# A change to a kernel

A Trainium2 kernel in raw Bass. Each change is traced through the code before it is run; then its result is given, and at the end why.

## The inputs

From the reference program:

~~~python
D_MODEL = 1024
BATCH = 1
SEQ = 128
DEPTH = 1
DEC_BATCH = 1
DEC_SEQ = 512
PAST_LEN = 256
GRID_W = 64
GLA_HEADS = 4
GLA_DK = 64
GLA_DV = 128
GLA_QK = GLA_HEADS * GLA_DK
GLA_V = GLA_HEADS * GLA_DV
GLA_LOWRANK = 16
GLA_GATE_NORM = 16.0
GLA_CHUNK = 64
NA_HEADS = 8
NA_HD = 64
NA_W = NA_HEADS * NA_HD
NA_WIN_ROWS = 8
NA_WIN_COLS = 16
D_FF = 2816
CONV_W = 3
EPS = 1e-6
Q_BLOCK = 128
IN_SIZES = (GLA_QK, GLA_QK, GLA_V, GLA_V, GLA_LOWRANK, GLA_LOWRANK, NA_W, NA_W, NA_W, D_MODEL, D_MODEL)
D_IN = sum(IN_SIZES)
kernel_name = 'hybrid_gla_natten_prefix_dit_step'
_drawn_inputs = setup_inputs
def setup_inputs(seed: int = 0) -> dict:
    key = jax.random.key(seed)
    ks = jax.random.split(key, 28)
    nrm = lambda kk, shape, s=1.0: jax.random.normal(kk, shape, jnp.float32) * s
    gain = lambda kk, shape: 1.0 + 0.02 * jax.random.normal(kk, shape, jnp.float32)
    L = DEPTH
    return {
        'x_prompt': nrm(ks[0], (BATCH, SEQ, D_MODEL)),
        'x_sample': nrm(ks[1], (DEC_BATCH, DEC_SEQ, D_MODEL)),
        'c': nrm(ks[2], (DEC_BATCH, D_MODEL)),
        'cache_na_k': nrm(ks[3], (DEC_BATCH, L, PAST_LEN, NA_HEADS, NA_HD)),
        'cache_na_v': nrm(ks[4], (DEC_BATCH, L, PAST_LEN, NA_HEADS, NA_HD)),
        'state_gla_fwd': nrm(ks[5], (DEC_BATCH, L, GLA_HEADS, GLA_DK, GLA_DV), 2.0),
        'state_gla_bwd': nrm(ks[6], (DEC_BATCH, L, GLA_HEADS, GLA_DK, GLA_DV), 2.0),
        'c_ctx': nrm(ks[7], (D_MODEL,)),
        'w_ada': nrm(ks[8], (L, D_MODEL, 6 * D_MODEL), 0.3 * D_MODEL ** -0.5),
        'b_ada': nrm(ks[9], (L, 6 * D_MODEL), 0.02),
        'g_norm_mix': gain(ks[10], (L, D_MODEL)),
        'w_in': nrm(ks[11], (L, D_MODEL, D_IN), D_MODEL ** -0.5),
        'w_alpha_fwd': nrm(ks[12], (L, GLA_LOWRANK, GLA_QK), GLA_LOWRANK ** -0.5),
        'b_alpha_fwd': nrm(ks[13], (L, GLA_QK), 0.1),
        'w_alpha_bwd': nrm(ks[14], (L, GLA_LOWRANK, GLA_QK), GLA_LOWRANK ** -0.5),
        'b_alpha_bwd': nrm(ks[15], (L, GLA_QK), 0.1),
        'g_gla_norm': gain(ks[16], (L, GLA_DV)),
        'g_q_norm': gain(ks[17], (L, NA_HD)),
        'g_k_norm': gain(ks[18], (L, NA_HD)),
        'rpb': nrm(ks[19], (L, NA_HEADS, 2 * NA_WIN_ROWS - 1, 2 * NA_WIN_COLS - 1), 0.1),
        'w_gla_o': nrm(ks[20], (L, GLA_V, D_MODEL), GLA_V ** -0.5),
        'w_na_o': nrm(ks[21], (L, NA_W, D_MODEL), NA_W ** -0.5),
        'w_out': nrm(ks[22], (L, D_MODEL, D_MODEL), D_MODEL ** -0.5),
        'g_norm_ffn': gain(ks[23], (L, D_MODEL)),
        'w_up': nrm(ks[24], (L, D_MODEL, 2 * D_FF), D_MODEL ** -0.5),
        'w_conv': nrm(ks[25], (L, CONV_W, 2 * D_FF), CONV_W ** -0.5),
        'b_conv': nrm(ks[26], (L, 2 * D_FF), 0.02),
        'w_down': nrm(ks[27], (L, D_FF, D_MODEL), D_FF ** -0.5),
    }
def setup_inputs(seed=0):
    import zlib
    import numpy as np
    out = dict(_drawn_inputs(seed))
    spreads = {}
    factors = {'cache_na_k': 8.0,
     'cache_na_v': 7.984,
     'state_gla_fwd': 8.0,
     'state_gla_bwd': 8.0,
     'g_gla_norm': 37.787,
     'g_q_norm': 8.0,
     'g_k_norm': 8.049,
     'rpb': 8.0,
     'w_na_o': 2.776,
     'g_norm_ffn': 8.0,
     'b_conv': 8.0}
    for name, (base, spread) in spreads.items():
        noise = np.random.default_rng([zlib.crc32(name.encode()), seed]).standard_normal(out[name].shape)
        drawn = base * np.exp(spread * noise) if base else spread * noise
        out[name] = __import__('jax').numpy.asarray(drawn.astype(out[name].dtype))
    for name, factor in factors.items():
        out[name] = (out[name] * factor).astype(out[name].dtype)
    return out
~~~

## The kernel

This version passes the check below. Parts that the changes do not touch are left out, as marked.

~~~python
from contextlib import ExitStack
import concourse.bass as bass
from concourse import mybir
P = 128
F32 = mybir.dt.float32
F32R = mybir.dt.float32r
U8 = mybir.dt.uint8
I32 = mybir.dt.int32
ACT = mybir.ActivationFunctionType
ALU = mybir.AluOpType
AX = mybir.AxisListType
D = 1024
NK = D // P
SAMPLE, CONTEXT = 512, 128
TOK = SAMPLE + CONTEXT
NT = TOK // P
HALF = TOK // 2
BANK = 512
PAST = 256
GH, DK, DV = 4, 64, 128
NH, HD = 8, 64
GRID_W, ROWS = 64, 8
GC = 16
WR, WC = 8, 16
D_FF = 2816
NF = D_FF // P
EPS = 1e-6
MASKED = -8e30
IN_Z = 1536
IN_NA, IN_MGLA, IN_MNA = 1568, 3104, 4128
C_Z = 0
C_GLA = 1
C_NA = C_GLA + 12
C_MG = C_NA + 12
C_POST = C_MG + 8
C_OUT = C_POST + 16
C_UP = C_OUT + 8
C_DOWN = C_UP + 2 * NF
DOWN_K = [8, 7, 7]
ADA_FIRST = 16
ADA_SLOTS = 6
ADA_HI = 4
ADA_LAG = 2
ADA_REST = 48 - ADA_FIRST
# ... lines 45 to 47 left out
KEYS = [(0, 2, 384), (0, 3, 0), (1, 3, 0), (2, 2, 640)]
N_LEVEL = 8
def hybrid_dit_step(nc, x_prompt, x_sample, c, cache_k, cache_v, state_f, state_b, c_ctx, w_ada, b_ada,
# ... lines 51 to 53 left out
    with ExitStack() as ctx:
        base = 16512
        def at(name, offset, shape, dt=F32):
            return nc.alloc_sbuf_tensor_at(name, [P] + list(shape), dt, offset=base + offset)
        def sem(name):
            return ctx.enter_context(nc.semaphore(name))
        ident = at("ident", 0, [P])
# ... lines 61 to 63 left out
        mod = at("mod", 3072, [48, 2])
        a1 = at("a1", 3456, [NK, 2])
        a2 = at("a2", 3456, [NK, 2])
# ... lines 67 to 70 left out
        RAW = 3712
# ... lines 72 to 74 left out
        H = RAW + 24576
        h_hi = at("h_hi", H, [NK, TOK], F32R)
        h_lo = at("h_lo", H + 20480, [NK, TOK], F32R)
        R = H + 40960
# ... lines 79 to 83 left out
        xT = at("xT", R + 107616, [NK, TOK])
        x_sq = at("x_sq", R + 87136, [2, TOK])
        rstd = at("rstd", R + 92256, [TOK])
        h_t = at("h_t", R + 94816, [TOK])
        h_f = at("h_f", R + 97376, [2, TOK])
        cond_sig = at("cond_sig", R + 102496, [2 * NK])
        cond = at("cond", R + 102560, [2, NK])
        rpb_rows = at("rpb_rows", R + 0, [NH, ROWS, 31])
# ... lines 92 to 105 left out
        Y = at("Y", R + 87040, [4, NT, P + 1])
        U = at("U", R + 97376, [12, TOK])
        A = at("A", R + 107616, [2, NT, 2, P])
        kt = at("kt", R + 97376, [2, NT, 256])
        S = at("S", R + 87040, [2, 4, 2, DV])
# ... lines 111 to 125 left out
        bias = at("bias", R + 88064, [2, 896])
# ... lines 127 to 146 left out
        zeros = at("zeros", R + 67584, [HALF])
        x2 = at("x2", R + 123008, [NK, TOK])
        rstd2 = at("rstd2", R + 0, [TOK])
        h2_t = at("h2_t", R + 2560, [TOK])
        h2_f = at("h2_f", R + 5120, [2, TOK])
        ua = at("ua", R + 0, [TOK + 3])
        ug = at("ug", R + 2592, [TOK + 3])
        ca = at("ca", R + 5184, [TOK + 1])
# ... lines 155 to 157 left out
        yT = at("yT", R + 0, [2, TOK])
        y_tok = at("y_tok", R + 5120, [2, NT, P])
        PJ = ctx.enter_context(nc.psum_tensor("PJ", [P, 4 * BANK], F32))
        PA = ctx.enter_context(nc.psum_tensor("PA", [P, 4 * BANK], F32))
        def halves(ps, pair):
            return ps[:, pair * 2 * BANK:(pair + 1) * 2 * BANK].rearrange("p (b n) -> p b n", b=2)[:, :, 0:HALF]
        def by_half(t):
            return t.rearrange("p (b n) -> p b n", b=2)
# ... lines 166 to 173 left out
        hi_done, lo_done, slot_freed = sem("hi_done"), sem("lo_done"), sem("slot_freed")
# ... lines 175 to 177 left out
        xt_ps, xt_cp, xt_sq, xt_st = sem("xt_ps"), sem("xt_cp"), sem("xt_sq"), sem("xt_st")
        kct_ps, kct_cp = sem("kct_ps"), sem("kct_cp")
        rows_set, mod_ps, mod_set, a1_set = sem("rows_set"), sem("mod_ps"), sem("mod_set"), sem("a1_set")
        rs_ln, rs_done = sem("rs_ln"), sem("rs_done")
        ht_set, hf_set, hhi_set, hlo_set = sem("ht_set"), sem("hf_set"), sem("hhi_set"), sem("hlo_set")
        bias8_set = sem("bias8_set")
        tile_ready, tile_freed = sem("tile_ready"), sem("tile_freed")
        la_ps, la_abs, la_exp, la_ln, la_min, la_sub, la_sum = (sem(n) for n in (
# ... lines 186 to 207 left out
        xc_in = [sem("xc_in0"), sem("xc_in1")]
        out_ps, xc_ps, xc_cp, x2_set, x2_sqd, x2_st, zero_set = (sem(n) for n in (
            "out_ps", "xc_ps", "xc_cp", "x2_set", "x2_sqd", "x2_st", "zero_set"))
        rs2_ln, rs2_done, h2t_set, h2f_set, h2hi_set, h2lo_set, pad_set = (sem(n) for n in (
            "rs2_ln", "rs2_done", "h2t_set", "h2f_set", "h2hi_set", "h2lo_set", "pad_set"))
        up_ps, ua_set, ug_set, ca_step, cg_step, silu_set, prod_set, acthi_set, actlo_set = (sem(n) for n in (
            "up_ps", "ua_set", "ug_set", "ca_step", "cg_step", "silu_set", "prod_set", "acthi_set", "actlo_set"))
        dn_ps, y_set, yt_ps, y_cp, y_stored = (sem(n) for n in ("dn_ps", "y_set", "yt_ps", "y_cp", "y_stored"))
        w_in_v = w_in[0].rearrange("(k p) n -> p k n", p=P)
        w_ada_v = w_ada[0].rearrange("(k p) n -> p k n", p=P)
        w_go_v = w_gla_o[0].rearrange("(k p) n -> p k n", p=P)
# ... lines 219 to 223 left out
        ys_v = y_sample[0].rearrange("(t p) d -> p t d", p=P)
# ... lines 225 to 227 left out
            def chunk(slot, n, src, col, free, k=8, src2=None):
                if free is not None:
                    sp.wait_ge(lo_done, free)
                    sp.sem_inc(slot_freed, 1)
                if src2 is None:
                    sp.dma_start(wraw[:, slot, 0:4, :], src[:, n:n + 4, bass.ds(col, P)]).then_inc(raw_in[slot], 16)
                    sp.dma_start(wraw[:, slot, 4:k, :], src[:, n + 4:n + k, bass.ds(col, P)]).then_inc(raw_in[slot], 16)
                else:
                    sp.dma_start(wraw[:, slot, 0:4, :], src[:, 0:4, bass.ds(col, P)]).then_inc(raw_in[slot], 16)
                    sp.dma_start(wraw[:, slot, 4:8, :], src2[:, 0:4, bass.ds(col, P)]).then_inc(raw_in[slot], 16)
            def ada_piece(at_, q):
                return w_ada_v[:, 2 * q:2 * q + 2, at_:at_ + 4 * P] if isinstance(at_, int) else \
                    w_ada_v[:, 2 * q:2 * q + 2, bass.ds(at_, 4 * P)]
# ... lines 241 to 262 left out
            def ada_rest_piece(a, at_):
                sp.dma_start(ada_rest[:, a, :, :], ada_piece(at_, a)).then_inc(ada2_in[a], 16)
# ... lines 265 to 296 left out
            def lo(slot, ready, k=8):
                pool.wait_ge(hi_done, ready)
                pool.tensor_tensor(wlo[:, slot, 0:k, :], wraw[:, slot, 0:k, :],
                                   whi[:, slot, 0:k, :].bitcast(F32), ALU.subtract).then_inc(lo_done, 1)
# ... lines 301 to 349 left out
        def _(pe):
            def project(slot, ready, hi, lo, ps, pair, k0=0, k1=8, w0=0, start=True, stop=True, done=None):
                if ready is not None:
                    pe.wait_ge(lo_done, ready)
                for k in range(k0, k1):
                    for b in range(2):
                        out = ps[:, (2 * pair + b) * BANK:(2 * pair + b) * BANK + HALF]
                        tok = slice(b * HALF, (b + 1) * HALF)
                        pe.matmul(out, whi[:, slot, w0 + k, :], hi(k)[:, tok], start=start and k == k0, stop=False)
                        pe.matmul(out, whi[:, slot, w0 + k, :], lo(k)[:, tok], start=False, stop=False)
                    for b in range(2):
                        out = ps[:, (2 * pair + b) * BANK:(2 * pair + b) * BANK + HALF]
                        tok = slice(b * HALF, (b + 1) * HALF)
                        mm = pe.matmul(out, wlo[:, slot, w0 + k, :], hi(k)[:, tok], start=False, stop=stop and k == k1 - 1)
                if done is not None:
                    mm.then_inc(done, 1)
# ... lines 366 to 372 left out
            def x_stats(f):
                pe.wait_ge(xt_sq, f + 1)
                for b in range(2):
                    mm = pe.matmul(PJ[:, b * BANK:b * BANK + HALF], ones[:, :], x_sq[:, f % 2, b * HALF:(b + 1) * HALF],
                                   start=f == 0, stop=f == NK - 1)
                mm.then_inc(xt_st, 1)
            def modulation(out, w_hi, w_lo, q):
                for k in range(2):
                    pe.matmul(out, cond4[:, 2 * q + k, :], w_hi[:, k, :], start=q == 0 and k == 0, stop=False)
                    mm = pe.matmul(out, cond4[:, 2 * q + k, :], w_lo[:, k, :], start=False, stop=q == 3 and k == 1)
                return mm
            for f in range(NK + ADA_LAG):
                if f < NK:
                    if f == 1:
                        pe.wait_ge(cvec_done, 1)
                    if f >= 2:
                        pe.wait_ge(xt_cp, f - 1)
                    for t in range(NT):
                        tr = pe.transpose(PA[:, (f % 2) * 1024 + t * P:(f % 2) * 1024 + (t + 1) * P],
                                          x_rows[:, t, f * P:(f + 1) * P], ident[:, :])
                    tr.then_inc(xt_ps, 1)
                if 1 <= f <= NK:
                    x_stats(f - 1)
                if f >= ADA_LAG:
                    if f == ADA_LAG:
                        pe.wait_ge(cond_done, 3)
                    for a in (2 * (f - ADA_LAG), 2 * (f - ADA_LAG) + 1):
                        pe.wait_ge(ada_lod, a + 1)
                        if a % 4 == 0 and a >= 8:
                            pe.wait_ge(rows_set, a // 4 - 1)
# ... lines 403 to 440 left out
            def next_bank():
                n = bank_seq[0]
                bank_seq[0] += 1
                if n >= 4:
                    pe.wait_ge(lv_cp, n - 3)
                return (n % 4) * BANK
            def v_rows():
                pe.wait_ge(tile_freed, 9)
                pe.wait_ge(la_abs, 4)
                pe.wait_ge(la_min, 4)
                for t in range(NT):
                    at_ = next_bank()
                    for f in range(4):
                        tr = pe.transpose(PA[:, at_ + f * P:at_ + (f + 1) * P], U[:, 4 + f, t * P:(t + 1) * P], ident[:, :])
                    tr.then_inc(vt_ps, 1)
            def level(n):
                w = n % 2
                pe.wait_ge(lv_set, n + 1)
                for r in range(2):
                    for t0 in (0, 2, 4):
                        at_ = next_bank()
                        for t in range(t0, min(t0 + 2, NT)):
                            for dt in range(2):
                                o = at_ + ((t - t0) * 2 + dt) * P
                                mm = pe.matmul(PA[:, o:o + P], lvl[64 * r:64 * r + 64, w, 2 + dt, t * P:(t + 1) * P],
                                               lvl[64 * r:64 * r + 64, w, dt, t * P:(t + 1) * P], start=True, stop=True)
                        mm.then_inc(lv_ps, 1)
            def key_rows():
                for d in range(2):
                    pe.wait_ge(lv_set, N_LEVEL + d + 1)
                    for t0 in (0, 2, 4):
                        at_ = next_bank()
                        for t in range(t0, min(t0 + 2, NT)):
                            for dt in range(2):
                                o = at_ + ((t - t0) * 2 + dt) * P
                                tr = pe.transpose(PA[:, o:o + P], lvl[:, d, 2 + dt, t * P:(t + 1) * P], ident[:, :])
                        tr.then_inc(kt_ps, 1)
# ... lines 478 to 612 left out
            def rest(j, pieces_):
                for a in pieces_:
                    pe.wait_ge(ada2_lod, j * 4 + (a + 1))
                    modulation(PA[0:4, 1024:1536], ada_rest_hi[:, a % 2], ada_rest_lo[:, a], a).then_inc(ada2_used, 1)
# ... lines 617 to 630 left out
                mm.then_inc(ada2_ps, 1)
            pe.wait_ge(mixlo_set, NK)
            pe.wait_ge(ada2_cp, NK)
            pe.wait_ge(zero_set, 2)
            for b in range(2):
                pe.matmul(PA[:, (2 + b) * BANK:(2 + b) * BANK + HALF], ones[:, :], zeros[:, :], start=True, stop=False)
            def x2_stats(slot, stop):
                for b in range(2):
                    mm = pe.matmul(PA[:, (2 + b) * BANK:(2 + b) * BANK + HALF], ones[:, :],
                                   x2_sq[:, slot, b * HALF:(b + 1) * HALF], start=False, stop=stop)
                mm.then_inc(x2_st, 1)
            mh = lambda k: mix_hi[:, k, :]
            ml = lambda k: mix_lo[:, k, :]
            with pe.Fori(0, 4) as i:
                for b in range(2):
                    if b == 0:
                        pe.wait_ge(x2_set, i * 2)
                    project((b + 1) % 2, i * 2 + (C_OUT + b + 1), mh, ml, PJ, b, done=out_ps)
                    pe.wait_ge(xc_in[b], i * 32 + 32)
                    pe.wait_ge(xc_cp, i * 2 + b)
# ... lines 651 to 654 left out
                    x2_stats((b + 1) % 2, False)
            pe.wait_ge(x2_sqd, NK)
            x2_stats(1, True)
            pe.wait_ge(h2lo_set, NK)
            with pe.Fori(0, NF) as j:
                pe.wait_ge(ua_set, j)
                project(1, j * 2 + (C_UP + 1), hh, hl, PJ, 0, done=up_ps)
                pe.wait_ge(ug_set, j)
                project(0, j * 2 + (C_UP + 2), hh, hl, PJ, 1, done=up_ps)
            pe.wait_ge(actlo_set, NF)
            with pe.Fori(0, 4) as i:
                for b in range(2):
                    pe.wait_ge(y_set, i * 2)
                    k0 = 0
                    for q in range(3):
                        n = 3 * b + q
                        project((n + 1) % 2, i * 6 + (C_DOWN + n + 1), lambda k, k0=k0: act_hi[:, k0 + k, :],
                                lambda k, k0=k0: act_lo[:, k0 + k, :], PJ, b, k1=DOWN_K[q],
                                start=q == 0, stop=q == 2, done=dn_ps)
                        k0 += DOWN_K[q]
                        if n == 3:
                            pe.wait_ge(y_set, i * 2 + 1)
                            pe.wait_ge(y_cp, i * 2)
                            for t in range(NT):
                                tr = pe.transpose(PA[:, t * P:(t + 1) * P], yT[:, 0, t * P:(t + 1) * P], ident[:, :])
                            tr.then_inc(yt_ps, 1)
                pe.wait_ge(y_set, i * 2 + 2)
                for t in range(NT):
                    tr = pe.transpose(PA[:, 1024 + t * P:1024 + (t + 1) * P], yT[:, 1, t * P:(t + 1) * P], ident[:, :])
                tr.then_inc(yt_ps, 1)
        def level_view(x, w):
            return lvl[:, x[0], 2 * x[1]:2 * x[1] + 2, :].rearrange("p d (t a b c) -> p (d t a) b c", t=NT, b=2, c=w)
        def y_view(d):
            return Y[:, 2 * d:2 * d + 2, :, :].rearrange("p d t n -> p (d t) n")
        @block.scalar
        def _(act):
            def on_constant():
                act.wait_ge(const_set, 4)
            def hi(slot, loaded):
                act.wait_ge(raw_in[slot], loaded * 32)
                act.activation(whi[:, slot, :, :], wraw[:, slot, :, :], ACT.Copy).then_inc(hi_done, 1)
            conv = w_conv[0].rearrange("t (r n) -> t r n", n=P)
            act.dma_start(vec_rows[V_C:V_C + 8, 1, :], c[0].rearrange("(r n) -> r n", n=P)).then_inc(cvec_in, 16)
            act.dma_start(vec_rows[V_CCTX:V_CCTX + 8, 1, :], c_ctx.rearrange("(r n) -> r n", n=P)).then_inc(cvec_in, 16)
            act.dma_start(pick[0:4, :], tables[0:4, 1280:1282]).then_inc(tab_in, 16)
# ... lines 700 to 707 left out
            act.activation(cond_sig[:, :], vec[:, 1, V_C:V_C + 16], ACT.Sigmoid).then_inc(cond_sg, 1)
            act.wait_ge(const_set, 4)
            for f in range(NK + ADA_LAG):
                if f < NK:
                    act.wait_ge(xt_cp, f + 1)
                    if f >= 2:
                        act.wait_ge(xt_st, f - 1)
                    act.activation(x_sq[:, f % 2, :], xT[:, f, :], ACT.Square).then_inc(xt_sq, 1)
                if f >= ADA_LAG:
                    for a in (2 * (f - ADA_LAG), 2 * (f - ADA_LAG) + 1):
                        act.wait_ge(ada_in[a % ADA_SLOTS], 16 * (a // ADA_SLOTS + 1))
                        if a >= ADA_HI:
                            act.wait_ge(ada_used, a - ADA_HI + 1)
                        act.activation(ada_hi[:, a % ADA_HI], ada_first[:, a % ADA_SLOTS], ACT.Copy).then_inc(ada_hid, 1)
            act.wait_ge(xt_st, NK)
            act.activation(by_half(rstd[:, :]), halves(PJ, 0), ACT.Ln, bias=eps[:, :], scale=1.0 / D).then_inc(rs_ln, 1)
            act.wait_ge(rs_ln, 1)
            act.activation(rstd[:, :], rstd[:, :], ACT.Exp, scale=-0.5).then_inc(rs_done, 1)
            act.wait_ge(kct_ps, 1)
            act.activation(kcT[:, :, :].rearrange("p a b -> p (a b)"), PA[:, 0:1024], ACT.Copy).then_inc(kct_cp, 1)
            act.wait_ge(rpb_moved, 16 * GC)
            act.dma_start(window[:, :], tables[:, 384:384 + 896]).then_inc(mask_in, 16)
            act.dma_start(level_mask[:, :, :].bitcast(I32), level_masks).then_inc(mask_in, 16)
            hi(0, 1)
            for k in range(NK):
                act.wait_ge(hf_set, k + 1)
                act.activation(h_hi[:, k, :], h_f[:, k % 2, :], ACT.Copy).then_inc(hhi_set, 1)
            hi(1, 1)
            act.wait_ge(bias8_set, 1)
            act.wait_ge(tile_ready, 1)
# ... lines 738 to 790 left out
            def gla_square(hd):
                act.activation(og_sq[:, hd % 2, :], oT[:, hd, :], ACT.Square).then_inc(og_sqd, 1)
# ... lines 793 to 854 left out
            def rest_hi(j, a):
                act.wait_ge(ada2_in[a], j * 16 + 16)
                act.wait_ge(ada2_used, j * 4 + max(a - 1, 0))
                act.activation(ada_rest_hi[:, a % 2], ada_rest[:, a], ACT.Copy).then_inc(ada2_hid, 1)
# ... lines 859 to 872 left out
            with act.Fori(0, 4) as i:
                for b in range(2):
                    act.wait_ge(out_ps, i * 2 + (b + 1))
                    hi((b + 1) % 2, i + (26 + b))
                    on_constant()
                    act.wait_ge(xc_ps, i * 2 + (b + 1))
                    act.activation(x2[:, bass.ds(i * 2 + b, 1), :], PA[:, 0:TOK].unsqueeze(1), ACT.Copy).then_inc(xc_cp, 1)
                    on_constant()
                    act.wait_ge(x2_set, i * 2 + (b + 1))
                    act.wait_ge(x2_st, i * 2 + b)
                    act.activation(x2_sq[:, b:b + 1, :], x2[:, bass.ds(i * 2 + b, 1), :], ACT.Square).then_inc(x2_sqd, 1)
            act.wait_ge(x2_st, NK + 1)
            act.activation(by_half(rstd2[:, :]), halves(PA, 1), ACT.Ln, bias=eps[:, :], scale=1.0 / D).then_inc(rs2_ln, 1)
            act.wait_ge(rs2_ln, 1)
            act.activation(rstd2[:, :], rstd2[:, :], ACT.Exp, scale=-0.5).then_inc(rs2_done, 1)
            for k in range(NK):
                act.wait_ge(h2f_set, k + 1)
                act.activation(h_hi[:, k, :], h2_f[:, k % 2, :], ACT.Copy).then_inc(h2hi_set, 1)
            act.wait_ge(pad_set, 2)
            with act.Fori(0, NF) as j:
                for b, (u, step, done) in enumerate(((ua, ca_step, ua_set), (ug, cg_step, ug_set))):
# ... lines 894 to 904 left out
                act.activation(act_hi[:, bass.ds(j, 1), 0:SAMPLE], ca[:, 0:SAMPLE].unsqueeze(1), ACT.Copy)
                act.activation(act_hi[:, bass.ds(j, 1), SAMPLE:TOK], ca[:, SAMPLE + 1:TOK + 1].unsqueeze(1), ACT.Copy)\
                   .then_inc(acthi_set, 1)
            def down(i, last):
                for n in range(6):
                    act.wait_ge(dn_ps, i * 6 + (n + 1))
                    if not (last and n >= 4):
                        hi((n + 1) % 2, i * 3 + ((C_DOWN + 2 + n) // 2 + 1))
                    if n in (3, 5):
                        b = 0 if n == 3 else 1
                        act.wait_ge(yt_ps, i * 2 + (b + 1))
                        act.wait_ge(y_stored, i * 64)
                        act.activation(y_tok[:, b, :, :].rearrange("p t n -> p (t n)"), PA[:, b * 1024:b * 1024 + TOK],
                                       ACT.Copy).then_inc(y_cp, 1)
                        act.wait_ge(y_cp, i * 2 + (b + 1))
                        act.dma_start(ys_v[:, :, bass.ds(i * 256 + b * P, P)], y_tok[:, b, 0:4, :]).then_inc(y_stored, 16)
                        act.dma_start(y_prompt[0][:, bass.ds(i * 256 + b * P, P)], y_tok[:, b, 4, :]).then_inc(y_stored, 16)
            with act.Fori(0, 3) as i:
                down(i, False)
            down(3, True)
            act.wait_ge(y_stored, 16 * 16)
            act.wait_ge(ko_stored, 4 * 16)
            act.wait_ge(s_stored, 2 * 16)
            act.wait_ge(nv_stored, 16)
        @block.vector
        def _(dve):
            def bc(ap, shape):
                return ap.to_broadcast(shape)
            def on_constant():
                dve.wait_ge(const_set, 4)
# ... lines 935 to 949 left out
            def rows_out(g):
                dve.wait_ge(ada_used, 4 * g + 4)
                dve.tensor_copy(mod_rows[0:4, g, :], PJ[0:4, (2 + g % 2) * BANK:(3 + g % 2) * BANK]).then_inc(rows_set, 1)
            for f in range(NK + ADA_LAG):
# ... lines 954 to 956 left out
                if f >= ADA_LAG:
                    for a in (2 * (f - ADA_LAG), 2 * (f - ADA_LAG) + 1):
                        dve.wait_ge(ada_hid, a + 1)
                        dve.tensor_tensor(ada_lo[:, a % ADA_SLOTS], ada_first[:, a % ADA_SLOTS],
                                          ada_hi[:, a % ADA_HI].bitcast(F32), ALU.subtract).then_inc(ada_lod, 1)
                    if f - ADA_LAG >= 2 and (f - ADA_LAG) % 2 == 0:
                        rows_out((f - ADA_LAG) // 2 - 1)
            rows_out(3)
            dve.wait_ge(vec_ps, 3)
            dve.tensor_copy(vec[:, 0, 0:ROWS_0], PA[:, 1024:1024 + ROWS_0])
# ... lines 967 to 974 left out
            dve.wait_ge(a1_set, 1)
            dve.tensor_tensor(a1[:, :, :], a1[:, :, :], bc(vec[:, 0, V_GMIX:V_GMIX + NK].unsqueeze(2), [P, NK, 2]),
                              ALU.mult).then_inc(a1_set, 1)
            def modulated(src, rs, t, f, sc_, sh, t_set, f_set, hi_set, lo_set):
                def low(k):
                    dve.wait_ge(hi_set, k + 1)
                    dve.tensor_tensor(h_lo[:, k, :], f[:, k % 2, :], h_hi[:, k, :].bitcast(F32), ALU.subtract)\
                       .then_inc(lo_set, 1)
                for k in range(NK):
                    if k >= 1:
                        dve.wait_ge(f_set, k)
                    dve.tensor_tensor(t[:, :], src[:, k, :], rs[:, :], ALU.mult).then_inc(t_set, 1)
                    dve.wait_ge(t_set, k + 1)
                    if k >= 2:
                        dve.wait_ge(lo_set, k - 1)
                    dve.tensor_scalar(f[:, k % 2, 0:SAMPLE], t[:, 0:SAMPLE], sc_[:, k, 0:1], sh(k, 0), ALU.mult, ALU.add)
                    dve.tensor_scalar(f[:, k % 2, SAMPLE:TOK], t[:, SAMPLE:TOK], sc_[:, k, 1:2], sh(k, 1), ALU.mult, ALU.add)\
                       .then_inc(f_set, 1)
                    if k >= 1:
                        low(k - 1)
                low(NK - 1)
            dve.wait_ge(a1_set, 2)
            dve.wait_ge(rs_done, 1)
            modulated(xT, rstd, h_t, h_f, a1, lambda k, r: mod[:, k, r:r + 1], ht_set, hf_set, hhi_set, hlo_set)
            dve.memset(Y[:, :, :, 0:1], 0.0).then_inc(const_set, 1)
            for m in range(4):
                dve.wait_ge(la_abs, m + 1)
# ... lines 1002 to 1019 left out
            def copied(ins):
                ins.then_inc(lv_cp, 1)
                bank_seq[0] += 1
            def bank():
                return (bank_seq[0] % 4) * BANK
# ... lines 1025 to 1033 left out
                    def tokens(y, first):
                        return y[:, :, first:first + P].rearrange("p m (a b c) -> p m a b c", b=2, c=w)[:, :, :, 0, :]
                    def border(y):
                        v = y[:, :, w:w + P - w + 1:2 * w] if pairs > 1 else y[:, :, w:w + 1]
                        return v.unsqueeze(3).to_broadcast(sh)
                    q = lvl[:, b, 0:2, :].rearrange("p d (t a b c) -> p (d t) a b c", t=NT, b=2, c=w)
                    k = lvl[:, b, 2:4, :].rearrange("p d (t a b c) -> p (d t) a b c", t=NT, b=2, c=w)
                    def later(y, first):
                        if pairs == 1:
                            return y[:, :, first:first + w].unsqueeze(2)
                        return y[:, :, first - w:first - w + P].rearrange("p m (a b c) -> p m a b c", b=2, c=w)[:, :, :, 1, :]
# ... lines 1045 to 1058 left out
            def decayed(n):
                dve.wait_ge(lv_exp, n)
                dve.tensor_tensor(lvl[:, n % 2, :, :], lvl[:, n % 2, :, :], U[:, 0:4, :], ALU.mult).then_inc(lv_set, 1)
            def score_copy(n):
                for r in range(2):
                    for g, t0 in enumerate((0, 2, 4)):
                        nt = min(2, NT - t0)
                        dve.wait_ge(lv_ps, 6 * n + 3 * r + g + 1)
                        copied(dve.copy_predicated(
                            A[:, r, t0:t0 + nt, :, :].rearrange("p t d n -> p (t d) n"),
                            bc(level_mask[:, n, :].unsqueeze(1), [P, 2 * nt, P]),
                            PA[:, bank():bank() + nt * 256].rearrange("p (m n) -> p m n", n=P)))
# ... lines 1071 to 1107 left out
            def gla_low(hd):
                dve.wait_ge(og_hid, hd + 1)
                dve.tensor_tensor(og_lo[:, hd, :], oT[:, hd, :], og_hi[:, hd, :].bitcast(F32), ALU.subtract)\
                   .then_inc(og_lod, 1)
# ... lines 1112 to 1194 left out
            dve.tensor_tensor(a2[:, :, :], a2[:, :, :], bc(vec[:, 0, V_GFFN:V_GFFN + NK].unsqueeze(2), [P, NK, 2]),
                              ALU.mult).then_inc(mod_all, 1)
            dve.wait_ge(mod_all, 2)
            dve.memset(zeros[:, :], 0.0).then_inc(zero_set, 1)
            dve.memset(x2_sq[:, 1, :], 0.0).then_inc(zero_set, 1)
            def pieces(pair):
                o = pair * 2 * BANK
                return ((slice(0, HALF), PJ[:, o:o + HALF], 0),
                        (slice(HALF, SAMPLE), PJ[:, o + BANK:o + BANK + SAMPLE - HALF], 0),
                        (slice(SAMPLE, TOK), PJ[:, o + BANK + SAMPLE - HALF:o + BANK + HALF], 1))
            with dve.Fori(0, 4) as i:
                for b in range(2):
                    dve.wait_ge(xc_cp, i * 2 + (b + 1))
                    dve.wait_ge(out_ps, i * 2 + (b + 1))
                    for cols, ps, req in pieces(b):
                        x_ = x2[:, bass.ds(i * 2 + b, 1), cols]
                        ins = dve.scalar_tensor_tensor(
                            out=x_, in0=ps.unsqueeze(1),
                            scalar=mod[:, bass.ds(i * 2 + (2 * NK + b), 1), req:req + 1].rearrange("p a b -> p (a b)"),
                            in1=x_, op0=ALU.mult, op1=ALU.add)
                    ins.then_inc(x2_set, 1)
            dve.wait_ge(rs2_done, 1)
            modulated(x2, rstd2, h2_t, h2_f, a2, lambda k, r: mod[:, 3 * NK + k, r:r + 1], h2t_set, h2f_set, h2hi_set, h2lo_set)
            dve.wait_ge(h2lo_set, NK)
            dve.memset(ua[:, :], 0.0).then_inc(pad_set, 1)
            dve.memset(ug[:, :], 0.0).then_inc(pad_set, 1)
            n = TOK + 1
            def tap(s, col):
                return vec[:, s, bass.ds(col, 1)]
# ... lines 1224 to 1255 left out
_INS = ["x_prompt", "x_sample", "c", "cache_na_k", "cache_na_v", "state_gla_fwd", "state_gla_bwd", "c_ctx", "w_ada",
        "b_ada", "g_norm_mix", "w_in", "w_alpha_fwd", "b_alpha_fwd", "w_alpha_bwd", "b_alpha_bwd", "g_gla_norm",
        "g_q_norm", "g_k_norm", "rpb", "w_gla_o", "w_na_o", "w_out", "g_norm_ffn", "w_up", "w_conv", "b_conv", "w_down"]
_OUTS = [(1, CONTEXT, D), (1, SAMPLE, D), (1, 1, CONTEXT, NH, HD), (1, 1, CONTEXT, NH, HD),
# ... lines 1260 to 1268 left out
    col = p % GC
    for at_, first, group, offsets in ((384, 1, None, (-1, 0, 1)), (768, 0, 0, (0, 1)), (1024, 3, 3, (-1, 0))):
# ... lines 1271 to 1282 left out
def kernel(**inputs):
# ... lines 1284 to 1289 left out
    def add(name, a):
        arrays[f"in_{name}_dram"] = a
        args.append(nc.dram_tensor(f"in_{name}_dram", a.shape, _mybir.dt.from_np(a.dtype), kind="ExternalInput").ap())
# ... lines 1293 to 1296 left out
    for i, shape in enumerate(_OUTS):
        args.append(nc.dram_tensor(f"out_{i}_dram", shape, F32, kind="ExternalOutput").ap())
# ... lines 1299 to 1302 left out
~~~

## The check

Each version is built for the chip and then run in the instruction-level simulator with its race detector on. The run must end, and the outputs must be finite and agree with the reference within bounds. A version can fail by a data race, a semaphore race, a deadlock, NaN or inf, wrong values, a read of memory that it has not written, or a refusal by the build. The simulator fills memory that was never written with NaN and refuses most reads of bytes that still belong to an earlier tile. The race detector takes semaphore waits and drains, with what follows from them, as order. Queue order serves between TensorE's matmuls and transposes, except in the row-tile case below; on another engine it does not order a compute instruction's write after an earlier compute instruction's read, whatever the distance. It also counts as data races, when nothing orders them, two engines on one PSUM bank and 32-partition quadrant, reads included; two matmuls from different row tiles of one tiling mode into one bank and quadrant; and two Pool instructions in which different Q7 cores both read or both write the same 16 partitions, the cores being counted from each operand's start partition. A wait on an engine's compute instruction covers its earlier compute instructions. Most reads of SBUF or PSUM bytes last written under another tensor's name are refused, padding included.

## Change 1, to the kernel above

~~~diff
--- before.py
+++ after.py
@@ -84,8 +84,7 @@
         xT = at("xT", R + 107616, [NK, TOK])
         x_sq = at("x_sq", R + 87136, [2, TOK])
         rstd = at("rstd", R + 92256, [TOK])
-        h_t = at("h_t", R + 94816, [TOK])
-        h_f = at("h_f", R + 97376, [2, TOK])
+        h_t = at("h_t", R + 94816, [2, TOK])
         cond_sig = at("cond_sig", R + 102496, [2 * NK])
         cond = at("cond", R + 102560, [2, NK])
         rpb_rows = at("rpb_rows", R + 0, [NH, ROWS, 31])
@@ -147,8 +146,7 @@
         zeros = at("zeros", R + 67584, [HALF])
         x2 = at("x2", R + 123008, [NK, TOK])
         rstd2 = at("rstd2", R + 0, [TOK])
-        h2_t = at("h2_t", R + 2560, [TOK])
-        h2_f = at("h2_f", R + 5120, [2, TOK])
+        h2_t = at("h2_t", R + 2560, [2, TOK])
         ua = at("ua", R + 0, [TOK + 3])
         ug = at("ug", R + 2592, [TOK + 3])
         ca = at("ca", R + 5184, [TOK + 1])
@@ -179,7 +177,7 @@
         kct_ps, kct_cp = sem("kct_ps"), sem("kct_cp")
         rows_set, mod_ps, mod_set, a1_set = sem("rows_set"), sem("mod_ps"), sem("mod_set"), sem("a1_set")
         rs_ln, rs_done = sem("rs_ln"), sem("rs_done")
-        ht_set, hf_set, hhi_set, hlo_set = sem("ht_set"), sem("hf_set"), sem("hhi_set"), sem("hlo_set")
+        ht_set, hhi_set, hlo_set = sem("ht_set"), sem("hhi_set"), sem("hlo_set")
         bias8_set = sem("bias8_set")
         tile_ready, tile_freed = sem("tile_ready"), sem("tile_freed")
         la_ps, la_abs, la_exp, la_ln, la_min, la_sub, la_sum = (sem(n) for n in (
@@ -208,8 +206,8 @@
         xc_in = [sem("xc_in0"), sem("xc_in1")]
         out_ps, xc_ps, xc_cp, x2_set, x2_sqd, x2_st, zero_set = (sem(n) for n in (
             "out_ps", "xc_ps", "xc_cp", "x2_set", "x2_sqd", "x2_st", "zero_set"))
-        rs2_ln, rs2_done, h2t_set, h2f_set, h2hi_set, h2lo_set, pad_set = (sem(n) for n in (
-            "rs2_ln", "rs2_done", "h2t_set", "h2f_set", "h2hi_set", "h2lo_set", "pad_set"))
+        rs2_ln, rs2_done, h2t_set, h2hi_set, h2lo_set, pad_set = (sem(n) for n in (
+            "rs2_ln", "rs2_done", "h2t_set", "h2hi_set", "h2lo_set", "pad_set"))
         up_ps, ua_set, ug_set, ca_step, cg_step, silu_set, prod_set, acthi_set, actlo_set = (sem(n) for n in (
             "up_ps", "ua_set", "ug_set", "ca_step", "cg_step", "silu_set", "prod_set", "acthi_set", "actlo_set"))
         dn_ps, y_set, yt_ps, y_cp, y_stored = (sem(n) for n in ("dn_ps", "y_set", "yt_ps", "y_cp", "y_stored"))
@@ -381,7 +379,7 @@
                     pe.matmul(out, cond4[:, 2 * q + k, :], w_hi[:, k, :], start=q == 0 and k == 0, stop=False)
                     mm = pe.matmul(out, cond4[:, 2 * q + k, :], w_lo[:, k, :], start=False, stop=q == 3 and k == 1)
                 return mm
-            for f in range(NK + ADA_LAG):
+            for f in range(NK + ADA_LAG + 1):
                 if f < NK:
                     if f == 1:
                         pe.wait_ge(cvec_done, 1)
@@ -393,10 +391,10 @@
                     tr.then_inc(xt_ps, 1)
                 if 1 <= f <= NK:
                     x_stats(f - 1)
-                if f >= ADA_LAG:
-                    if f == ADA_LAG:
+                if f > ADA_LAG:
+                    if f == ADA_LAG + 1:
                         pe.wait_ge(cond_done, 3)
-                    for a in (2 * (f - ADA_LAG), 2 * (f - ADA_LAG) + 1):
+                    for a in (2 * (f - ADA_LAG) - 2, 2 * (f - ADA_LAG) - 1):
                         pe.wait_ge(ada_lod, a + 1)
                         if a % 4 == 0 and a >= 8:
                             pe.wait_ge(rows_set, a // 4 - 1)
@@ -631,7 +629,8 @@
                 mm.then_inc(ada2_ps, 1)
             pe.wait_ge(mixlo_set, NK)
             pe.wait_ge(ada2_cp, NK)
-            pe.wait_ge(zero_set, 2)
+            pe.wait_ge(zero_set, 1)
+            pe.wait_ge(x2_set, 1)
             for b in range(2):
                 pe.matmul(PA[:, (2 + b) * BANK:(2 + b) * BANK + HALF], ones[:, :], zeros[:, :], start=True, stop=False)
             def x2_stats(slot, stop):
@@ -643,8 +642,7 @@
             ml = lambda k: mix_lo[:, k, :]
             with pe.Fori(0, 4) as i:
                 for b in range(2):
-                    if b == 0:
-                        pe.wait_ge(x2_set, i * 2)
+                    pe.wait_ge(x2_set, i * 2 + b)
                     project((b + 1) % 2, i * 2 + (C_OUT + b + 1), mh, ml, PJ, b, done=out_ps)
                     pe.wait_ge(xc_in[b], i * 32 + 32)
                     pe.wait_ge(xc_cp, i * 2 + b)
@@ -655,33 +653,49 @@
                     x2_stats((b + 1) % 2, False)
             pe.wait_ge(x2_sqd, NK)
             x2_stats(1, True)
-            pe.wait_ge(h2lo_set, NK)
-            with pe.Fori(0, NF) as j:
-                pe.wait_ge(ua_set, j)
-                project(1, j * 2 + (C_UP + 1), hh, hl, PJ, 0, done=up_ps)
-                pe.wait_ge(ug_set, j)
-                project(0, j * 2 + (C_UP + 2), hh, hl, PJ, 1, done=up_ps)
-            pe.wait_ge(actlo_set, NF)
-            with pe.Fori(0, 4) as i:
-                for b in range(2):
-                    pe.wait_ge(y_set, i * 2)
+            pe.wait_ge(x2_set, NK + 1)
+            pe.wait_ge(lo_done, C_UP + 2)
+            for k in range(NK):
+                pe.wait_ge(h2lo_set, k + 1)
+                for b in range(2):
+                    project((b + 1) % 2, None, hh, hl, PJ, b, k0=k, k1=k + 1, start=k == 0, stop=k == NK - 1,
+                            done=up_ps if k == NK - 1 else None)
+            with pe.Fori(0, NF - 1) as j:
+                pe.wait_ge(ua_set, j + 1)
+                project(1, j * 2 + (C_UP + 3), hh, hl, PJ, 0, done=up_ps)
+                pe.wait_ge(ug_set, j + 1)
+                project(0, j * 2 + (C_UP + 4), hh, hl, PJ, 1, done=up_ps)
+            def out_rows(b, done, copied):
+                pe.wait_ge(y_set, done)
+                if copied is not None:
+                    pe.wait_ge(y_cp, copied)
+                for t in range(NT):
+                    tr = pe.transpose(PA[:, b * 1024 + t * P:b * 1024 + (t + 1) * P], yT[:, b, t * P:(t + 1) * P], ident[:, :])
+                tr.then_inc(yt_ps, 1)
+            def down_step(i, first):
+                for b in range(2):
                     k0 = 0
+                    if not first:
+                        pe.wait_ge(y_set, i * 2 + (b - 1))
                     for q in range(3):
                         n = 3 * b + q
+                        if q == 2:
+                            pe.wait_ge(actlo_set, NF)
                         project((n + 1) % 2, i * 6 + (C_DOWN + n + 1), lambda k, k0=k0: act_hi[:, k0 + k, :],
                                 lambda k, k0=k0: act_lo[:, k0 + k, :], PJ, b, k1=DOWN_K[q],
                                 start=q == 0, stop=q == 2, done=dn_ps)
                         k0 += DOWN_K[q]
                         if n == 3:
-                            pe.wait_ge(y_set, i * 2 + 1)
-                            pe.wait_ge(y_cp, i * 2)
-                            for t in range(NT):
-                                tr = pe.transpose(PA[:, t * P:(t + 1) * P], yT[:, 0, t * P:(t + 1) * P], ident[:, :])
-                            tr.then_inc(yt_ps, 1)
-                pe.wait_ge(y_set, i * 2 + 2)
-                for t in range(NT):
-                    tr = pe.transpose(PA[:, 1024 + t * P:1024 + (t + 1) * P], yT[:, 1, t * P:(t + 1) * P], ident[:, :])
-                tr.then_inc(yt_ps, 1)
+                            out_rows(0, i * 2 + 1, None if first else i * 2 - 1)
+                        if n == 0 and not first:
+                            out_rows(1, i * 2, i * 2 - 2)
+            pe.wait_ge(ua_set, NF)
+            pe.wait_ge(ug_set, NF)
+            pe.wait_ge(actlo_set, NF - 1)
+            down_step(0, True)
+            with pe.Fori(0, 3) as i:
+                down_step(i + 1, False)
+            out_rows(1, 8, 6)
         def level_view(x, w):
             return lvl[:, x[0], 2 * x[1]:2 * x[1] + 2, :].rearrange("p d (t a b c) -> p (d t a) b c", t=NT, b=2, c=w)
         def y_view(d):
@@ -693,6 +707,10 @@
             def hi(slot, loaded):
                 act.wait_ge(raw_in[slot], loaded * 32)
                 act.activation(whi[:, slot, :, :], wraw[:, slot, :, :], ACT.Copy).then_inc(hi_done, 1)
+            def shifted(k, t_set, t, shift, hi_set):
+                act.wait_ge(t_set, k + 1)
+                act.activation(h_hi[:, k, 0:SAMPLE], t[:, k % 2, 0:SAMPLE], ACT.Identity, bias=shift[:, 0:1])
+                act.activation(h_hi[:, k, SAMPLE:TOK], t[:, k % 2, SAMPLE:TOK], ACT.Identity, bias=shift[:, 1:2]).then_inc(hi_set, 1)
             conv = w_conv[0].rearrange("t (r n) -> t r n", n=P)
             act.dma_start(vec_rows[V_C:V_C + 8, 1, :], c[0].rearrange("(r n) -> r n", n=P)).then_inc(cvec_in, 16)
             act.dma_start(vec_rows[V_CCTX:V_CCTX + 8, 1, :], c_ctx.rearrange("(r n) -> r n", n=P)).then_inc(cvec_in, 16)
@@ -708,17 +726,17 @@
             act.activation(cond_sig[:, :], vec[:, 1, V_C:V_C + 16], ACT.Sigmoid).then_inc(cond_sg, 1)
             act.wait_ge(const_set, 4)
             for f in range(NK + ADA_LAG):
-                if f < NK:
-                    act.wait_ge(xt_cp, f + 1)
-                    if f >= 2:
-                        act.wait_ge(xt_st, f - 1)
-                    act.activation(x_sq[:, f % 2, :], xT[:, f, :], ACT.Square).then_inc(xt_sq, 1)
                 if f >= ADA_LAG:
                     for a in (2 * (f - ADA_LAG), 2 * (f - ADA_LAG) + 1):
                         act.wait_ge(ada_in[a % ADA_SLOTS], 16 * (a // ADA_SLOTS + 1))
                         if a >= ADA_HI:
                             act.wait_ge(ada_used, a - ADA_HI + 1)
                         act.activation(ada_hi[:, a % ADA_HI], ada_first[:, a % ADA_SLOTS], ACT.Copy).then_inc(ada_hid, 1)
+                if f < NK:
+                    act.wait_ge(xt_cp, f + 1)
+                    if f >= 2:
+                        act.wait_ge(xt_st, f - 1)
+                    act.activation(x_sq[:, f % 2, :], xT[:, f, :], ACT.Square).then_inc(xt_sq, 1)
             act.wait_ge(xt_st, NK)
             act.activation(by_half(rstd[:, :]), halves(PJ, 0), ACT.Ln, bias=eps[:, :], scale=1.0 / D).then_inc(rs_ln, 1)
             act.wait_ge(rs_ln, 1)
@@ -730,8 +748,7 @@
             act.dma_start(level_mask[:, :, :].bitcast(I32), level_masks).then_inc(mask_in, 16)
             hi(0, 1)
             for k in range(NK):
-                act.wait_ge(hf_set, k + 1)
-                act.activation(h_hi[:, k, :], h_f[:, k % 2, :], ACT.Copy).then_inc(hhi_set, 1)
+                shifted(k, ht_set, h_t, mod[:, k, :], hhi_set)
             hi(1, 1)
             act.wait_ge(bias8_set, 1)
             act.wait_ge(tile_ready, 1)
@@ -877,17 +894,16 @@
                     on_constant()
                     act.wait_ge(xc_ps, i * 2 + (b + 1))
                     act.activation(x2[:, bass.ds(i * 2 + b, 1), :], PA[:, 0:TOK].unsqueeze(1), ACT.Copy).then_inc(xc_cp, 1)
+                    act.wait_ge(x2_st, i * 2 + b)
+                    act.wait_ge(x2_set, i * 2 + (b + 2))
                     on_constant()
-                    act.wait_ge(x2_set, i * 2 + (b + 1))
-                    act.wait_ge(x2_st, i * 2 + b)
                     act.activation(x2_sq[:, b:b + 1, :], x2[:, bass.ds(i * 2 + b, 1), :], ACT.Square).then_inc(x2_sqd, 1)
             act.wait_ge(x2_st, NK + 1)
             act.activation(by_half(rstd2[:, :]), halves(PA, 1), ACT.Ln, bias=eps[:, :], scale=1.0 / D).then_inc(rs2_ln, 1)
             act.wait_ge(rs2_ln, 1)
             act.activation(rstd2[:, :], rstd2[:, :], ACT.Exp, scale=-0.5).then_inc(rs2_done, 1)
             for k in range(NK):
-                act.wait_ge(h2f_set, k + 1)
-                act.activation(h_hi[:, k, :], h2_f[:, k % 2, :], ACT.Copy).then_inc(h2hi_set, 1)
+                shifted(k, h2t_set, h2_t, mod[:, 3 * NK + k, :], h2hi_set)
             act.wait_ge(pad_set, 2)
             with act.Fori(0, NF) as j:
                 for b, (u, step, done) in enumerate(((ua, ca_step, ua_set), (ug, cg_step, ug_set))):
@@ -905,23 +921,32 @@
                 act.activation(act_hi[:, bass.ds(j, 1), 0:SAMPLE], ca[:, 0:SAMPLE].unsqueeze(1), ACT.Copy)
                 act.activation(act_hi[:, bass.ds(j, 1), SAMPLE:TOK], ca[:, SAMPLE + 1:TOK + 1].unsqueeze(1), ACT.Copy)\
                    .then_inc(acthi_set, 1)
-            def down(i, last):
+            def rows_out(b, n, stored):
+                act.wait_ge(yt_ps, n)
+                if stored is not None:
+                    act.wait_ge(y_stored, stored)
+                act.activation(y_tok[:, b, :, :].rearrange("p t n -> p (t n)"), PA[:, b * 1024:b * 1024 + TOK],
+                               ACT.Copy).then_inc(y_cp, 1)
+                act.wait_ge(y_cp, n)
+                col = (n - 1) * P
+                act.dma_start(ys_v[:, :, cols(col)], y_tok[:, b, 0:4, :]).then_inc(y_stored, 16)
+                act.dma_start(y_prompt[0][:, cols(col)], y_tok[:, b, 4, :]).then_inc(y_stored, 16)
+            def cols(col):
+                return slice(col, col + P) if isinstance(col, int) else bass.ds(col, P)
+            def down(i, first, last):
                 for n in range(6):
                     act.wait_ge(dn_ps, i * 6 + (n + 1))
                     if not (last and n >= 4):
                         hi((n + 1) % 2, i * 3 + ((C_DOWN + 2 + n) // 2 + 1))
-                    if n in (3, 5):
-                        b = 0 if n == 3 else 1
-                        act.wait_ge(yt_ps, i * 2 + (b + 1))
-                        act.wait_ge(y_stored, i * 64)
-                        act.activation(y_tok[:, b, :, :].rearrange("p t n -> p (t n)"), PA[:, b * 1024:b * 1024 + TOK],
-                                       ACT.Copy).then_inc(y_cp, 1)
-                        act.wait_ge(y_cp, i * 2 + (b + 1))
-                        act.dma_start(ys_v[:, :, bass.ds(i * 256 + b * P, P)], y_tok[:, b, 0:4, :]).then_inc(y_stored, 16)
-                        act.dma_start(y_prompt[0][:, bass.ds(i * 256 + b * P, P)], y_tok[:, b, 4, :]).then_inc(y_stored, 16)
-            with act.Fori(0, 3) as i:
-                down(i, False)
-            down(3, True)
+                    if n == 0 and not first:
+                        rows_out(1, i * 2, i * 64 - 64)
+                    if n == 3:
+                        rows_out(0, i * 2 + 1, None if first else i * 64 - 32)
+            down(0, True, False)
+            with act.Fori(0, 2) as i:
+                down(i + 1, False, False)
+            down(3, False, True)
+            rows_out(1, 8, 192)
             act.wait_ge(y_stored, 16 * 16)
             act.wait_ge(ko_stored, 4 * 16)
             act.wait_ge(s_stored, 2 * 16)
@@ -959,8 +984,8 @@
                         dve.wait_ge(ada_hid, a + 1)
                         dve.tensor_tensor(ada_lo[:, a % ADA_SLOTS], ada_first[:, a % ADA_SLOTS],
                                           ada_hi[:, a % ADA_HI].bitcast(F32), ALU.subtract).then_inc(ada_lod, 1)
-                    if f - ADA_LAG >= 2 and (f - ADA_LAG) % 2 == 0:
-                        rows_out((f - ADA_LAG) // 2 - 1)
+                    if f - ADA_LAG >= 3 and (f - ADA_LAG) % 2 == 1:
+                        rows_out((f - ADA_LAG - 3) // 2)
             rows_out(3)
             dve.wait_ge(vec_ps, 3)
             dve.tensor_copy(vec[:, 0, 0:ROWS_0], PA[:, 1024:1024 + ROWS_0])
@@ -975,27 +1000,27 @@
             dve.wait_ge(a1_set, 1)
             dve.tensor_tensor(a1[:, :, :], a1[:, :, :], bc(vec[:, 0, V_GMIX:V_GMIX + NK].unsqueeze(2), [P, NK, 2]),
                               ALU.mult).then_inc(a1_set, 1)
-            def modulated(src, rs, t, f, sc_, sh, t_set, f_set, hi_set, lo_set):
+            def modulated(src, rs, t, sc_, sh, t_set, hi_set, lo_set):
                 def low(k):
                     dve.wait_ge(hi_set, k + 1)
-                    dve.tensor_tensor(h_lo[:, k, :], f[:, k % 2, :], h_hi[:, k, :].bitcast(F32), ALU.subtract)\
-                       .then_inc(lo_set, 1)
+                    for r, cols in enumerate((slice(0, SAMPLE), slice(SAMPLE, TOK))):
+                        ins = dve.scalar_tensor_tensor(out=h_lo[:, k, cols], in0=t[:, k % 2, cols], scalar=sh(k, r),
+                                                       in1=h_hi[:, k, cols].bitcast(F32), op0=ALU.add, op1=ALU.subtract)
+                    ins.then_inc(lo_set, 1)
                 for k in range(NK):
-                    if k >= 1:
-                        dve.wait_ge(f_set, k)
-                    dve.tensor_tensor(t[:, :], src[:, k, :], rs[:, :], ALU.mult).then_inc(t_set, 1)
-                    dve.wait_ge(t_set, k + 1)
                     if k >= 2:
                         dve.wait_ge(lo_set, k - 1)
-                    dve.tensor_scalar(f[:, k % 2, 0:SAMPLE], t[:, 0:SAMPLE], sc_[:, k, 0:1], sh(k, 0), ALU.mult, ALU.add)
-                    dve.tensor_scalar(f[:, k % 2, SAMPLE:TOK], t[:, SAMPLE:TOK], sc_[:, k, 1:2], sh(k, 1), ALU.mult, ALU.add)\
-                       .then_inc(f_set, 1)
+                    for r, cols in enumerate((slice(0, SAMPLE), slice(SAMPLE, TOK))):
+                        ins = dve.scalar_tensor_tensor(out=t[:, k % 2, cols], in0=src[:, k, cols], scalar=sc_[:, k, r:r + 1],
+                                                       in1=rs[:, cols], op0=ALU.mult, op1=ALU.mult)
+                    ins.then_inc(t_set, 1)
                     if k >= 1:
                         low(k - 1)
                 low(NK - 1)
             dve.wait_ge(a1_set, 2)
             dve.wait_ge(rs_done, 1)
-            modulated(xT, rstd, h_t, h_f, a1, lambda k, r: mod[:, k, r:r + 1], ht_set, hf_set, hhi_set, hlo_set)
+            modulated(xT, rstd, h_t, a1, lambda k, r: mod[:, k, r:r + 1], ht_set, hhi_set, hlo_set)
+            dve.wait_ge(hlo_set, NK)
             dve.memset(Y[:, :, :, 0:1], 0.0).then_inc(const_set, 1)
             for m in range(4):
                 dve.wait_ge(la_abs, m + 1)
@@ -1195,7 +1220,7 @@
             dve.tensor_tensor(a2[:, :, :], a2[:, :, :], bc(vec[:, 0, V_GFFN:V_GFFN + NK].unsqueeze(2), [P, NK, 2]),
                               ALU.mult).then_inc(mod_all, 1)
             dve.wait_ge(mod_all, 2)
-            dve.memset(zeros[:, :], 0.0).then_inc(zero_set, 1)
+            dve.memset(zeros[:, :], 0.0).then_inc(x2_set, 1)
             dve.memset(x2_sq[:, 1, :], 0.0).then_inc(zero_set, 1)
             def pieces(pair):
                 o = pair * 2 * BANK
@@ -1214,7 +1239,7 @@
                             in1=x_, op0=ALU.mult, op1=ALU.add)
                     ins.then_inc(x2_set, 1)
             dve.wait_ge(rs2_done, 1)
-            modulated(x2, rstd2, h2_t, h2_f, a2, lambda k, r: mod[:, 3 * NK + k, r:r + 1], h2t_set, h2f_set, h2hi_set, h2lo_set)
+            modulated(x2, rstd2, h2_t, a2, lambda k, r: mod[:, 3 * NK + k, r:r + 1], h2t_set, h2hi_set, h2lo_set)
             dve.wait_ge(h2lo_set, NK)
             dve.memset(ua[:, :], 0.0).then_inc(pad_set, 1)
             dve.memset(ug[:, :], 0.0).then_inc(pad_set, 1)
~~~

### Trace

1. The hunks in order.
- `h_t` grows to [2, TOK] (R+94816..99936) and `h_f` goes. `h2_t` grows to [2, TOK] (R+2560..7680) and `h2_f` goes. Semaphores `hf_set` and `h2f_set` go.
- PE ada loop: 11 trips, ada work one trip later.
- PE `zero_set`/`x2_set` waits change, with `x2_set` carrying one extra increment. `project` in the out loop waits at both b.
- PE first up pass is split by k. The rest is `Fori(0, NF - 1)`. The down phase becomes `down_step`, with `out_rows(1)` delayed into the next step.
- ACT: `shifted`, ada before Square, x2 waits renumbered, `rows_out` with new `y_stored` thresholds.
- DVE: `rows_out` is one trip later, `modulated` is rebuilt, a `hlo_set` wait is added, and the zeros memset increments `x2_set`.

2. Can the prologue lock up? PE at f handles a = 2(f-2)-2 and the next: f=3 gives 0,1; f=7 gives 8,9; f=10 gives 14,15. All 16 are covered. ACT trip f needs `ada_used` up to 2f-6, which PE trip f-1 supplies. That PE trip needs `xt_sq` f-1 and `ada_lod` 2f-6, given by ACT trip f-2 and DVE trip f-2. DVE `rows_out(0)` is at f=5 (needs `ada_used` 4, PE f=4), `rows_out(1)` at f=7 (8, PE f=6), `rows_out(2)` at f=9 (12, PE f=8). PE a=8 at f=7 needs `rows_set` 1 and a=12 at f=9 needs 2. Every edge points backwards.

3. Is a bank or slot shared wrongly there? `rows_out(0)` reads PJ bank 2 while a=4..7 go to bank 3, and a=8 waits for `rows_set`. `ada_lo[a % 6]` for a=6 follows `ada_hid` 7, behind ACT's wait on `ada_used` 3, past a=0's use. That closes it. The line that issues the modulation is left out.

4. `modulated`. k=0 writes t slot 0 and sets `t_set` 1. ACT waits for 1, writes `h_hi[0]` as t+shift, and sets `hi_set` 1. k=1 writes slot 1, then `low(0)` waits `hi_set` 1 and reads t slot 0. k=2 waits `lo_set` 1 before rewriting slot 0, and k=7 waits 6. ACT's read of the slot lies behind `hi_set`. The value is x·scale·rstd + shift, the same product regrouped, so values hold. ACT reads `mod` as a [P,1] bias. `t_set` comes from DVE after `a1_set` 2 (first use) or `mod_all` 2 (second). The writer of `mod` is in left-out lines.

5. Aliases. Y spans R+87040..97360 and overlaps `h_t`. The Y memset now follows `dve.wait_ge(hlo_set, NK)`, which covers DVE's own reads and ACT's. `ua`, `ug` and `ca` overlap `rstd2` and `h2_t`. The pad memsets follow `h2lo_set` 8, and ACT's up loop follows `pad_set` 2. The operands of the new `scalar_tensor_tensor` calls are all SBUF with one pointer scalar, which is legal.

6. `x2_set` numbering. After the memset it is 1; DVE (i,b) brings it to 2i+b+2. ACT waits `i * 2 + (b + 2)`, exact. PE reuses PJ pair b after (i-1,b), which is 2i+b, and that is the wait. `zeros` is covered by `x2_set` 1 and `x2_sq` slot 1 by `zero_set` 1. ACT rewrites slot 1 only after `x2_st` 1. All increments come from DVE in order.

7. First up pass. C_UP = 57, so chunks 57 (slot 1) and 58 (slot 0) need `lo_done` 59, the awaited value. Their `hi` calls are in ACT's out loop at i=3, loaded 29 and 30, so `lo_done` does not depend on this PE pass. PJ is free by `x2_set` 9. Start flags apply at k=0 only, in four separate banks. `h2lo_set` k+1 covers both `h_hi[k]` and `h_lo[k]`. `up_ps` reaches 1 and 2. The loop then waits 60+2j and 61+2j, ending at 100 and 101 for j=20. Correct.

8. Down on PE. C_DOWN = 101. q=0 and q=1 use rows 0..14, under `actlo_set` 21; q=2 uses 15..21 under 22. PJ is released by `ua_set` and `ug_set` 22. `yT` aliases `ua`/`ug`, but its first data needs the q=2 result, after `actlo_set` 22. Step i waits `y_set` 2i-1 and 2i, the previous users of pairs 0 and 1. `out_rows(1, i * 2, i * 2 - 2)` sends tile 2i, with the previous PA pair 1 tile being 2i-2. `out_rows(0)` sends 2i+1 after copy 2i-1. The last is 8 after 6. The DVE writer of `yT` is left out, yet PE's transposes precede the `dn_ps` increments that the next write to each slot requires.

9. Does ACT follow? Tile m is copied in the order 1, 2, ..., 8: tile 1 at i=0 n=3, tile 2 at i=1 n=0, tile 3 at i=1 n=3, and so on; tile 8 is after the loop. `yt_ps` and `y_cp` numbers match, and columns (m-1)·128 match. No cycle appears.

10. Do the `y_stored` waits protect `y_tok[:, b]`? Each tile issues two DMAs of +16, so 32. Tile m reuses the slot of m-2. The waits are:
- tile 2: i=1, 64-64 = 0, slot 1 not used before;
- tile 3: i=1, 64-32 = 32, while tiles 1 and 2 have been issued, 64 possible;
- tile 4: i=2, 64, with 96 possible;
- tile 7: 160, with 192 possible;
- tile 8: 192, with 224 possible.

The needed meaning is that the two DMAs of tile m-2 are done. The count 32(m-2) can be reached with tile m-1's increments standing in for some of tile m-2's.

11. Could queue order rescue it? All are issued from ACT. The Trainium skill's page "DMA: Bandwidth & Descriptors" says completion is not FIFO per issuing engine, and that two in-flight DMAs sharing one semaphore can satisfy a wait for the earlier one prematurely. So issue order gives nothing.

12. Did the old thresholds have the same hole? At b=0 of trip i the old wait was i·64, with exactly 64i issued, so every DMA had to be complete. At b=1 the same i·64 had already been met by that earlier wait. Those waits were exact. The new ones leave a tile in flight. Nothing else orders it: `yt_ps`, `y_cp` and `dn_ps` say nothing about stores.

13. First instance: tile 3 on ACT, `act.wait_ge(y_stored, 32)`, with tiles 1 and 2 outstanding. Tile 2's two increments of 16, or one from each tile, can meet it. Then `y_tok[:, 0]` is overwritten by the Copy while tile 1's store may still read it. The final `16 * 16` = 256 is exact again, so the run would end.

14. Weighing. Prologue, modulation, `x2_set` renumbering, the split up pass and the down schedule all close. The open fault is the wait on `y_stored` in `rows_out`, which different increments can meet. The overwrite of `y_tok` is its consequence as a data race, but the ambiguous wait is met first. The simulated timing might land the stores in order with right values, yet the order would not be proven. The forecast is a semaphore race.

Verdict before the run: it fails with a semaphore race (chance of passing: 14 in 100).

### Result

The version failed with a semaphore race.

~~~text
SemaphoreRace: Activation (I-4398) waits for semaphore $253 y_stored >= 32, which can be met by Activation (I-4323) (incremented it to 16), Activation (I-4324) (incremented it to 32) and also by Activation (I-4367) (incremented it to 48), Activation (I-4368) (incremented it to 64): on hardware the wait may pass after either.
~~~

## Trying a fix

Steps 10 to 13 found this: I-4323 and I-4324 are tile 1's stores, I-4367 and I-4368 tile 2's, and all four feed `y_stored` before tile 3 waits for 32. A repair can count each `y_tok` slot's stores alone, which keeps the other slot's stores in flight.

~~~diff
--- before.py
+++ after.py
@@ -211,5 +211,6 @@
         up_ps, ua_set, ug_set, ca_step, cg_step, silu_set, prod_set, acthi_set, actlo_set = (sem(n) for n in (
             "up_ps", "ua_set", "ug_set", "ca_step", "cg_step", "silu_set", "prod_set", "acthi_set", "actlo_set"))
-        dn_ps, y_set, yt_ps, y_cp, y_stored = (sem(n) for n in ("dn_ps", "y_set", "yt_ps", "y_cp", "y_stored"))
+        dn_ps, y_set, yt_ps, y_cp = (sem(n) for n in ("dn_ps", "y_set", "yt_ps", "y_cp"))
+        y_stored = [sem("y_stored0"), sem("y_stored1")]
         w_in_v = w_in[0].rearrange("(k p) n -> p k n", p=P)
         w_ada_v = w_ada[0].rearrange("(k p) n -> p k n", p=P)
@@ -925,11 +926,11 @@
                 act.wait_ge(yt_ps, n)
                 if stored is not None:
-                    act.wait_ge(y_stored, stored)
+                    act.wait_ge(y_stored[b], stored)
                 act.activation(y_tok[:, b, :, :].rearrange("p t n -> p (t n)"), PA[:, b * 1024:b * 1024 + TOK],
                                ACT.Copy).then_inc(y_cp, 1)
                 act.wait_ge(y_cp, n)
                 col = (n - 1) * P
-                act.dma_start(ys_v[:, :, cols(col)], y_tok[:, b, 0:4, :]).then_inc(y_stored, 16)
-                act.dma_start(y_prompt[0][:, cols(col)], y_tok[:, b, 4, :]).then_inc(y_stored, 16)
+                act.dma_start(ys_v[:, :, cols(col)], y_tok[:, b, 0:4, :]).then_inc(y_stored[b], 16)
+                act.dma_start(y_prompt[0][:, cols(col)], y_tok[:, b, 4, :]).then_inc(y_stored[b], 16)
             def cols(col):
                 return slice(col, col + P) if isinstance(col, int) else bass.ds(col, P)
@@ -940,13 +941,14 @@
                         hi((n + 1) % 2, i * 3 + ((C_DOWN + 2 + n) // 2 + 1))
                     if n == 0 and not first:
-                        rows_out(1, i * 2, i * 64 - 64)
+                        rows_out(1, i * 2, i * 32 - 32)
                     if n == 3:
-                        rows_out(0, i * 2 + 1, None if first else i * 64 - 32)
+                        rows_out(0, i * 2 + 1, None if first else i * 32)
             down(0, True, False)
             with act.Fori(0, 2) as i:
                 down(i + 1, False, False)
             down(3, False, True)
-            rows_out(1, 8, 192)
-            act.wait_ge(y_stored, 16 * 16)
+            rows_out(1, 8, 96)
+            act.wait_ge(y_stored[0], 8 * 16)
+            act.wait_ge(y_stored[1], 8 * 16)
             act.wait_ge(ko_stored, 4 * 16)
             act.wait_ge(s_stored, 2 * 16)
~~~

Slot 0 waits for 32, 64 and 96 before tiles 3, 5 and 7; slot 1 waits for 0, 32, 64 and 96 before tiles 2, 4, 6 and 8. Each count equals all that its semaphore has been issued, and the next stores follow the wait. Both end at 128. One semaphore is added where the change removed two, so the total should fit. A left-out use of `y_stored`, or a fault after tile 3, remains the risk, and a small one. Chance of passing: 88 in 100.

The patched version passed the check.

The run confirms that per-slot counts leave no ambiguous wait on `y_stored`, and that no fault after tile 3 was hidden behind it. It was a simulator run; the patched version was not run on a chip. The patch cures the fault: every threshold equals all that was issued on its semaphore. It gives up no overlap of the change and costs one more semaphore.

## Why change 1 failed

The Trainium skill's page "DMA: Bandwidth & Descriptors" decides the case: completion is not FIFO per issuing engine, and when two DMAs in flight share one semaphore, the later one's increments can fill the earlier one's count.

Before the change, the wait for `i * 64` ahead of each trip's first copy came when exactly 64i had been issued, so no store of an earlier trip was left in flight. A chip could store wrong rows with the changed waits (not run).

The trace in hindsight. Steps 10 to 13 decided it, and they hold, step 12's finding that the old waits were exact included. The failing run confirmed step 13's instance. The patched version alters only the `y_stored` semaphore, its increments and its waits, and keeps the order of the `rows_out` calls on ACT. Its pass therefore bears out in the simulator the parts that steps 2 to 9 closed. Step 3 rested partly on the left-out modulation call, step 4 on the unseen writer of `mod`, and step 8 on the unseen writer of `yT`.

To carry over. When a change lets one more DMA stay in flight before a wait on a shared completion semaphore, compare each threshold with all increments already issued. If it is smaller, and the increments left over are not ordered after those that the wait counts, the wait does not identify the buffer slot's own stores. The old second wait for `i * 64` in a trip was smaller than what had been issued, but it was safe, because the first wait for that count came before the trip's first stores were issued.
